# A change to a kernel

A Trainium2 kernel in Tile. Each change is traced through the code before it is run; then its result is given, and at the end why.

## The inputs

From the reference program:

~~~python
D_MODEL = 1024
BATCH = 1
SEQ = 256
DEPTH = 1
GRID_W = 64
D_MIX = D_MODEL
HEAD_DIM = 64
N_Q_HEADS = 8
N_KV_HEADS = 2
GQA_GROUP = N_Q_HEADS // N_KV_HEADS
ATTN_W = N_Q_HEADS * HEAD_DIM
KV_W = N_KV_HEADS * HEAD_DIM
LRU_W = D_MIX - ATTN_W
LRU_BLOCKS = 8
LRU_BW = LRU_W // LRU_BLOCKS
LRU_C = 8.0
CONV_W = 4
CONV_PAD_L = 2
ROPE_THETA = 10000.0
ROPE_HALF = HEAD_DIM // 2
Q_BLOCK = 128
N_EXPERTS = 32
TOP_K = 4
D_FF = D_MODEL
SWIGLU_ALPHA = 1.702
SWIGLU_LIMIT = 7.0
MOE_BLOCK = 256
NORM_EPS = 1e-5
IN_W = ATTN_W + 2 * KV_W + 2 * LRU_W
kernel_name = 'hybrid_attn_rglru_moe_encoder'
_drawn_inputs = setup_inputs
def setup_inputs(seed: int = 0) -> dict:
    key = jax.random.key(seed)
    ks = jax.random.split(key, 32)
    f32 = jnp.float32
    L = DEPTH
    def nrm(k, shape, fan_in):
        return jax.random.normal(k, shape, f32) * (fan_in ** -0.5)
    def gain(k, shape):
        return 1.0 + 0.05 * jax.random.normal(k, shape, f32)
    def bias(k, shape, s=0.01):
        return s * jax.random.normal(k, shape, f32)
    u = jax.random.uniform(ks[10], (L, 2, LRU_W), f32, minval=0.9, maxval=0.999)
    sgm = u ** (1.0 / LRU_C)
    lru_lam = jnp.log(sgm) - jnp.log1p(-sgm)
    return {
        'x': jax.random.normal(ks[0], (BATCH, SEQ, D_MODEL), f32),
        'norm1_g': gain(ks[1], (L, D_MODEL)),
        'w_in': nrm(ks[2], (L, D_MODEL, IN_W), D_MODEL),
        'q_norm_g': gain(ks[3], (L, HEAD_DIM)),
        'k_norm_g': gain(ks[4], (L, HEAD_DIM)),
        'conv_w': nrm(ks[5], (L, CONV_W, LRU_W), CONV_W),
        'conv_b': bias(ks[6], (L, LRU_W)),
        'lru_wa': nrm(ks[7], (L, 2, LRU_BLOCKS, LRU_BW, LRU_BW), LRU_BW),
        'lru_ba': bias(ks[8], (L, 2, LRU_W), 0.1),
        'lru_wi': nrm(ks[9], (L, 2, LRU_BLOCKS, LRU_BW, LRU_BW), LRU_BW),
        'lru_bi': bias(ks[11], (L, 2, LRU_W), 0.1),
        'lru_lam': lru_lam,
        'attn_out_g': gain(ks[12], (L, ATTN_W)),
        'lru_out_g': gain(ks[13], (L, LRU_W)),
        'w_out': nrm(ks[14], (L, D_MIX, D_MODEL), D_MIX),
        'norm2_g': gain(ks[15], (L, D_MODEL)),
        'w_router': nrm(ks[16], (L, D_MODEL, N_EXPERTS), D_MODEL),
        'b_router': bias(ks[17], (L, N_EXPERTS)),
        'w_gate': nrm(ks[18], (L, N_EXPERTS, D_MODEL, D_FF), D_MODEL),
        'b_gate': bias(ks[19], (L, N_EXPERTS, D_FF)),
        'w_up': nrm(ks[20], (L, N_EXPERTS, D_MODEL, D_FF), D_MODEL),
        'b_up': bias(ks[21], (L, N_EXPERTS, D_FF)),
        'w_down': nrm(ks[22], (L, N_EXPERTS, D_FF, D_MODEL), D_FF),
        'b_down': bias(ks[23], (L, N_EXPERTS, D_MODEL)),
        'final_g': gain(ks[24], (D_MODEL,)),
    }
def setup_inputs(seed=0):
    import zlib
    import numpy as np
    out = dict(_drawn_inputs(seed))
    spreads = {}
    factors = {'b_gate': 8.0, 'b_up': 23.963, 'b_down': 8.0}
    for name, (base, spread) in spreads.items():
        noise = np.random.default_rng([zlib.crc32(name.encode()), seed]).standard_normal(out[name].shape)
        drawn = base * np.exp(spread * noise) if base else spread * noise
        out[name] = __import__('jax').numpy.asarray(drawn.astype(out[name].dtype))
    for name, factor in factors.items():
        out[name] = (out[name] * factor).astype(out[name].dtype)
    return out
~~~

## The kernel

This version passes the check below. Parts that the changes do not touch are left out, as marked.

~~~python
import math
from contextlib import ExitStack
import numpy as np
import concourse.bass as bass
import concourse.tile as tile
from concourse import mybir
from concourse.masks import make_identity
F32 = mybir.dt.float32
BF = mybir.dt.bfloat16
I32 = mybir.dt.int32
F32R = mybir.dt.float32r
AF = mybir.ActivationFunctionType
OP = mybir.AluOpType
AX = mybir.AxisListType
PSUM = bass.MemoryType.PSUM
ET = mybir.EngineType
D = 1024
T = 256
NT = T // 128
KC = D // 128
NH = 8
NKV = 2
HD = 64
LW = 512
LC = LW // 128
E = 32
TOPK = 4
FF = 1024
IN_W = 1792
GRID_W = 64
RING = 20
LIMIT = 7.0
ALPHA = 1.702
def rope_table():
    m = HD // 4
    inv = np.float32(10000.0) ** (-np.arange(m, dtype=np.float32) / np.float32(m))
    tok = np.arange(T)
    pos = np.stack([tok // GRID_W, tok % GRID_W], 1).astype(np.float32)
    ang = (pos[:, :, None] * inv[None, None, :].astype(np.float32)).astype(np.float32)
    cs = np.stack([np.cos(ang), np.sin(ang)], 1).astype(np.float32)
    return np.ascontiguousarray(np.repeat(cs[:, :, :, None, :], 2, axis=3).reshape(T, 2, HD))
COLS = [("norm1_g", 8), ("conv_w", 16), ("conv_b", 4), ("lru_ba", 8), ("lru_bi", 8), ("lru_lam", 8),
        ("norm2_g", 8), ("attn_out_g", 4), ("lru_out_g", 4)]
OFF = {n: sum(c for _, c in COLS[:i]) for i, (n, _) in enumerate(COLS)}
NCOL = sum(c for _, c in COLS)
def packs(a):
    cols = np.concatenate([np.asarray(a[n]).reshape(c, 128) for n, c in COLS]).T
    rope = rope_table().reshape(NT, 128, 2 * HD).transpose(1, 0, 2).reshape(128, -1)
    heads = [np.broadcast_to(np.asarray(a[n]).reshape(1, HD), (128, HD)) for n in ("q_norm_g", "k_norm_g")]
    lru = [np.asarray(a[n])[0].reshape(2, LC, 2, 64, 64).transpose(2, 3, 0, 1, 4).reshape(128, -1)
           for n in ("lru_wa", "lru_wi")]
    wr = np.asarray(a["w_router"])[0].reshape(KC, 128, E).transpose(1, 0, 2).reshape(128, -1)
    br = np.broadcast_to(np.asarray(a["b_router"]).reshape(1, E), (128, E))
    return {"pack_a": np.ascontiguousarray(cols),
            "pack_b": np.ascontiguousarray(np.concatenate([rope] + heads + lru, 1)),
            "pack_c": np.ascontiguousarray(np.concatenate([wr, br], 1))}
def bc(ap, shape):
    return ap.to_broadcast(shape)
def body(ctx, tc, A, out):
    nc = tc.nc
    V, S, G, PE = nc.vector, nc.scalar, nc.gpsimd, nc.tensor
    ring = ctx.enter_context(tc.tile_pool(name="ring", bufs=RING))
    cst = ctx.enter_context(tc.tile_pool(name="cst", bufs=1))
    fctx = ExitStack()
    fr = fctx.enter_context(tc.tile_pool(name="fr", bufs=1))
    ctx.enter_context(tc.manual_schedule())
    def slot(shape, dt=F32):
        return ring.tile(shape, dt, name="w", tag="w")
    prm = cst.tile([128, NCOL], F32, name="prm")
    nc.sync.dma_start(prm, A["pack_a"])
    x1 = cst.tile([128, NT, D], F32, name="x1")
    x_d = A["x"][0].rearrange("(t p) d -> p t d", p=128)
    for t in range(NT):
        nc.sync.dma_start(x1[:, t, :], x_d[:, t, :])
    w_in_d = A["w_in"][0].rearrange("(k p) n -> p k n", p=128)
    wi = {}
    def load_w_in(i, parts=1):
        wi[i] = slot([128, KC, 256])
        n = KC // parts
        for j in range(parts):
            nc.sync.dma_start(wi[i][:, j * n:(j + 1) * n, :], w_in_d[:, j * n:(j + 1) * n, i * 256:(i + 1) * 256])
    load_w_in(3, 2)
    load_w_in(4)
    wrb = fr.tile([128, KC + 1, E], F32, name="wrb")
    wr, br = wrb[:, 0:KC], wrb[:, KC]
    scr = slot([128, NT, D])
    b3 = cst.tile([96, 2, FF], BF, name="b3")
    ident = cst.tile([128, 128], F32, name="ident")
    make_identity(nc, ident)
    eps = cst.tile([128, 1], F32, name="eps")
    V.memset(eps, 1e-5)
    magic = cst.tile([128, 20], I32, name="magic")
    V.memset(magic, 0x5F3759DF)
    ones = fr.tile([128, 128], F32, name="ones")
    V.memset(ones, 1.0)
    upper = fr.tile([128, 128], F32, name="upper")
    rstd2 = cst.tile([128, NT, 1], F32, name="rstd2")
    iota = cst.tile([128, 4, 64], F32, name="iota")
    emask = cst.tile([96, E], BF, name="emask")
    e4 = fr.tile([96, E], F32, name="e4")
    def late_constants():
        G.memset(upper, 1.0)
        G.affine_select(out=upper, in_=upper, pattern=[[1, 128]], compare_op=OP.is_gt, fill=0.0,
                        base=0, channel_multiplier=-1)
        G.iota(iota, pattern=[[1, 256]], base=1, channel_multiplier=0, allow_small_or_imprecise_dtypes=True)
        G.tensor_tensor(e4, ident[0:96, 0:32], ident[0:96, 32:64], OP.add)
        G.tensor_tensor(emask, e4, ident[0:96, 64:96], OP.add)
        G.tensor_tensor(wr, wr, bc(pcols("norm2_g", KC)[:, :, None], [128, KC, E]), OP.mult)
    pos = cst.tile([128, NT, E], F32, name="pos")
    gates = cst.tile([128, NT, E], F32, name="gates")
    cnti = cst.tile([1, E], I32, name="cnti")
    def pcol(nm, i=0):
        return prm[:, OFF[nm] + i: OFF[nm] + i + 1]
    def pcols(nm, n, i=0):
        return prm[:, OFF[nm] + i: OFF[nm] + i + n]
    def rsqrt(pool, ss, n, scale, eps):
        v = pool.tile([128, n], F32, name=f"rs_v{n}")
        y = pool.tile([128, n], F32, name=f"rs_y{n}", bufs=4 if n < 20 else 1)
        q = pool.tile([128, n], F32, name=f"rs_q{n}")
        V.tensor_scalar(v, ss, scale, eps, op0=OP.mult, op1=OP.add)
        yi = y.bitcast(I32)
        V.tensor_scalar(yi, v.bitcast(I32), 1, None, op0=OP.logical_shift_right)
# ... lines 123 to 132 left out
    def prefetch(n):
        for _ in range(n):
            m, e, c = plan.pop(0)
            s = slot([128, 2, D])
            if (m, e, c) == (2, E - 1, 3):
                for k in range(2):
                    nc.sync.dma_start(s[:, k], srcs[m][e, c][:, k])
            else:
                nc.sync.dma_start(s, w_out_d[c] if m == "o" else srcs[m][e, c])
            loaded[m, e, c] = s
    def weights(m, e):
        while (m, e, 3) not in loaded:
            prefetch(1)
        return [loaded.pop((m, e, c)) for c in range(4)]
    gs = cst.tile([128, NT, 1], F32, name="gs")
# ... lines 148 to 151 left out
def front(tc, outer, A, g):
    nc = tc.nc
    V, S, G, PE = nc.vector, nc.scalar, nc.gpsimd, nc.tensor
# ... lines 155 to 159 left out
    scr, wr, br, b3 = g["scr"], g["wr"], g["br"], g["b3"]
    pos, gates, cnti, upper = g["pos"], g["gates"], g["cnti"], g["upper"]
    eps, rstd2 = g["eps"], g["rstd2"]
    fr = g["fr"]
    with g["fctx"] as ctx:
        pctx = ctx.enter_context(ExitStack())
        pp = pctx.enter_context(tc.tile_pool(name="pf", bufs=8, space=PSUM))
        def ps(shape, dt=F32):
            return pp.tile(shape, dt, name="ps", tag="ps")
# ... lines 169 to 171 left out
        pkb = fr.tile([128, 384 + 4 * LC * 64], F32, name="pkb")
# ... lines 173 to 176 left out
        load_w_in(2)
        load_w_in(0)
        ss1 = fr.tile([128, NT], F32, name="ss1")
        xT = slot([128, KC, T])
        xH = slot([128, KC, T], F32R)
        xL = slot([128, KC, T], F32R)
        S.activation(ss1, ones[:, 0:NT], AF.Square)
        lam = pcols("lru_lam", 8)
        cc = fr.tile([128, 8], F32, name="cc")
        cch = fr.tile([128, 8], F32, name="cch")
        e1 = fr.tile([128, 8], F32, name="e1")
        e2 = fr.tile([128, 8], F32, name="e2")
        e3 = fr.tile([128, 8], F32, name="e3")
        S.activation(e1, lam, AF.Abs)
        S.activation(e1, e1, AF.Exp, scale=-1.0)
        V.tensor_scalar(e2, e1, 2.0, None, op0=OP.add)
        V.reciprocal(e2, e2)
        V.tensor_tensor(e1, e1, e2, OP.mult)
        V.tensor_tensor(e2, e1, e1, OP.mult)
        V.tensor_scalar(e3, e2, 1.0 / 17, 1.0 / 15, op0=OP.mult, op1=OP.add)
        for n in (13, 11, 9):
            V.tensor_tensor(e3, e3, e2, OP.mult)
            V.tensor_scalar(e3, e3, 1.0 / n, None, op0=OP.add)
        for t in range(NT):
            S.activation(scr[:, t, :], x1[:, t, :], AF.Square, accum_out=ss1[:, t:t + 1])
        xu = fr.tile([128, LC, 260], F32, name="xu", tag="xu")
        xc = fr.tile([128, LC, T], F32, name="xc", tag="xc")
        G.memset(xu[:, :, 0:2], 0.0)
        G.memset(xu[:, :, 258:260], 0.0)
        def x_trans(t):
            r = []
            for kg in range(2):
                p = ps([128, 4, 128])
                for k in range(4):
                    kk = kg * 4 + k
                    PE.transpose(p[:, k, :], x1[:, t, kk * 128:(kk + 1) * 128], ident)
                r.append(p)
            return r
        px = x_trans(0)
        px += x_trans(1)
        for i, p in enumerate(px):
            t, kg = i // 2, i % 2
            qd = (slice(None), slice(kg * 4, kg * 4 + 4), slice(t * 128, (t + 1) * 128))
            V.tensor_tensor(xT[qd], p, bc(pcols("norm1_g", 4, kg * 4)[:, :, None], [128, 4, 128]), OP.mult)
            S.activation(xH[qd], xT[qd], AF.Copy)
            G.tensor_tensor(xL[qd], xT[qd], xH[qd].bitcast(F32), OP.subtract)
        rstd1 = rsqrt(fr, ss1, NT, 1.0 / D, 1e-5)
        for n in (7, 5, 3, 1):
            V.tensor_tensor(e3, e3, e2, OP.mult)
            V.tensor_scalar(e3, e3, 1.0 / n, None, op0=OP.add)
        V.scalar_tensor_tensor(e3, e3, -8.0, e1, op0=OP.mult, op1=OP.mult)
        V.tensor_scalar(e2, lam, 0.0, 4.0, op0=OP.min, op1=OP.mult)
        V.tensor_tensor(cc, e3, e2, OP.add)
        V.tensor_scalar(cch, cc, 0.5, None, op0=OP.mult)
        hb = fr.tile([128, 16], F32, name="hb")
        V.tensor_scalar(hb, pcols("lru_ba", 16), 0.5, None, op0=OP.mult)
        rbc = fr.tile([128, T], F32, name="rbc")
        wh, wl = {}, {}
        def split_high(i, eng=None):
            wh[i] = slot([128, KC, 256], F32R)
            if eng is None:
                S.activation(wh[i], wi[i], AF.Copy)
            else:
                eng.tensor_copy(wh[i], wi[i])
        def split_low(i, eng):
            wl[i] = slot([128, KC, 256], F32R)
            eng.tensor_tensor(wl[i], wi[i], wh[i].bitcast(F32), OP.subtract)
        def proj_channel(i, h):
            p = ps([128, T])
            cs = slice(h * 128, (h + 1) * 128)
            if i not in wh:
                for k in range(KC):
                    PE.matmul(p, lhsT=wi[i][:, k, cs], rhs=xT[:, k, :], start=k == 0, stop=k == KC - 1)
                return p
            proj_high(p, i, h)
            proj_low(p, i, h)
            return p
        def proj_high(p, i, h):
            cs = slice(h * 128, (h + 1) * 128)
            for k in range(KC):
                PE.matmul(p, lhsT=wh[i][:, k, cs], rhs=xH[:, k, :], start=k == 0, stop=False)
                PE.matmul(p, lhsT=wh[i][:, k, cs], rhs=xL[:, k, :], start=False, stop=False)
        def proj_low(p, i, h):
            cs = slice(h * 128, (h + 1) * 128)
            for k in range(KC):
                PE.matmul(p, lhsT=wl[i][:, k, cs], rhs=xH[:, k, :], start=False, stop=k == KC - 1)
        def conv_tap(c, p):
            V.tensor_tensor(xu[:, c, 2:2 + T], p, rbc, OP.mult)
            S.activation(xc[:, c, :], xu[:, c, 0:T], AF.Identity, scale=pcol("conv_w", c),
                         bias=pcol("conv_b", c))
        def conv_sum(c):
            for j in range(1, 4):
                V.scalar_tensor_tensor(xc[:, c, :], xu[:, c, j:j + T], pcol("conv_w", j * LC + c),
                                       xc[:, c, :], op0=OP.mult, op1=OP.add)
        TH = slot([128, 2, LC, T])
        TI = slot([128, 2, LC, T])
        AA = slot([128, 2, LC, T])
        def gates_z(c, d):
            p = ps([128, 2, T])
            for kd_ in range(2):
                for n in range(2):
                    sl = slice(n * 64, n * 64 + 64)
                    PE.matmul(p[sl, kd_, :], lhsT=wg[sl, kd_, d, c, :], rhs=xc[sl, c, :], start=True, stop=True)
            return p
        def gates_act(c, d, p):
            j = d * LC + c
            S.activation(TH[:, d, c, :], p[:, 0, :], AF.Tanh, scale=0.5, bias=hb[:, j:j + 1])
            S.activation(TI[:, d, c, :], p[:, 1, :], AF.Tanh, scale=0.5, bias=hb[:, 8 + j:9 + j])
            S.activation(AA[:, d, c, :], TH[:, d, c, :], AF.Exp, scale=cc[:, j:j + 1], bias=cc[:, j:j + 1])
            S.activation(TH[:, d, c, :], TH[:, d, c, :], AF.Tanh, scale=cch[:, j:j + 1], bias=cch[:, j:j + 1])
        def gates_ti(c):
            V.scalar_tensor_tensor(TI[:, :, c, :], TI[:, :, c, :], 1.0, bc(xc[:, c:c + 1, :], [128, 2, T]),
                                   op0=OP.add, op1=OP.mult)
# ... lines 290 to 294 left out
        split_low(4, G)
        S.activation(rbc, pb.rearrange("p a b -> p (a b)"), AF.Copy)
        load_w_in(1)
        load_w_in(5)
# ... lines 299 to 322 left out
        tq = fr.tile([128, NT, 2, HD], F32, name="tq")
# ... lines 324 to 331 left out
        def proj_token(i):
            p = ps([128, NT, 256])
            for t in range(NT):
                ts = slice(t * 128, (t + 1) * 128)
                for k in range(KC):
                    PE.matmul(p[:, t, :], lhsT=xL[:, k, ts], rhs=wh[i][:, k, :], start=k == 0, stop=False)
                    PE.matmul(p[:, t, :], lhsT=xH[:, k, ts], rhs=wh[i][:, k, :], start=False, stop=False)
                for k in range(KC):
                    PE.matmul(p[:, t, :], lhsT=xH[:, k, ts], rhs=wl[i][:, k, :], start=False, stop=k == KC - 1)
            return p
        def head_ss(lo, n, dst):
            for t in range(NT):
                h = hq[:, t, lo:lo + n * HD]
                V.tensor_tensor(rr[:, 0, 0:n * HD], h, h, OP.mult)
                V.tensor_reduce(dst[:, t], rr[:, 0, 0:n * HD].rearrange("p (h d) -> p h d", d=HD),
                                axis=AX.X, op=OP.add)
        gates_act(1, 0, pz[2])
# ... lines 349 to 361 left out
        ssk = fr.tile([128, NT, NKV], F32, name="ssk")
        ssq = fr.tile([128, NT, NH], F32, name="ssq")
        kd = fr.tile([128, NT, NKV, 2, HD], F32, name="kd", tag="kd")
# ... lines 365 to 380 left out
        def rope_ss(t):
            h = hq[:, t, 256:512]
            V.tensor_tensor(rr[:, 0], h, h, OP.mult)
            V.tensor_reduce(ssq[:, t, 4:8], rr[:, 0].rearrange("p (h d) -> p h d", d=HD), axis=AX.X, op=OP.add)
        def rope_q(i, eng, t0=None):
            lo = i * 256
            w = rp if i == 0 else rr[:, 1:3]
            for t in range(NT) if t0 is None else (t0,):
                src = hq[:, t, lo:lo + 256].rearrange("p (h d) -> p h d", d=HD)
                a, b = w[:, 0], w[:, 1]
                for x_, u in ((a, 0), (b, 1)):
                    eng.tensor_tensor(x_.rearrange("p (h d) -> p h d", d=HD), src,
                                      bc(tq[:, t, u:u + 1, :], [128, 4, HD]), OP.mult)
                a4 = a.rearrange("p (g f i) -> p g f i", f=2, i=16)
                b4 = b.rearrange("p (g f i) -> p g f i", f=2, i=16)
                o4 = hq[:, t, lo:lo + 256].rearrange("p (g f i) -> p g f i", f=2, i=16)
                eng.tensor_tensor(o4[:, :, 0, :], a4[:, :, 0, :], b4[:, :, 1, :], OP.subtract)
                eng.tensor_tensor(o4[:, :, 1, :], a4[:, :, 1, :], b4[:, :, 0, :], OP.add)
        gg = slot([128, 2, LC, T])
        gx, gt = gg[:, 0], gg[:, 1]
        def gate_evac(h, pg):
            for c in range(2):
                V.tensor_tensor(gx[:, 2 * h + c, :], pg[c], rbc, OP.mult)
        def gate_gelu(h, eng):
            cs = slice(2 * h, 2 * h + 2)
            S.activation(gt[:, cs], gx[:, cs], AF.Square)
            eng.tensor_scalar(gt[:, cs], gt[:, cs], 0.044715, 1.0, op0=OP.mult, op1=OP.add)
            eng.tensor_tensor(gt[:, cs], gt[:, cs], gx[:, cs], OP.mult)
            S.activation(gt[:, cs], gt[:, cs], AF.Tanh, scale=math.sqrt(2.0 / math.pi))
        qT = fr.tile([128, 4, T], F32, name="qT", tag="xu")
        kT = fr.tile([128, NKV, T], F32, name="kT")
        def k_trans():
            p = ps([128, NKV, NT, 128])
            for v in range(NKV):
                for t in range(NT):
                    PE.transpose(p[:, v, t, :], kd[:, t, v].rearrange("p u d -> p (u d)"), ident)
            S.activation(kT.rearrange("p a b -> p (a b)"), p.rearrange("p v a b -> p (v a b)"), AF.Copy)
        def q_trans(t):
            p = ps([128, 4, 128])
            for j in range(4):
                PE.transpose(p[:, j, :], hq[:, t, j * 128:(j + 1) * 128], ident)
            S.activation(qT[:, :, t * 128:(t + 1) * 128], p, AF.Copy)
        at = pkb[:, 384:896].rearrange("p (c q) -> p c q", c=LC)
        mx = fr.tile([128, NT, 8], F32, name="mx")
        sm = fr.tile([128, NT, 8], F32, name="sm")
        ssa = fr.tile([128, NT], F32, name="ssa")
        mT = slot([128, KC, T])
        pso = {}
        def scores(t, v):
            pv = [ps([128, 2, T]) for _ in range(2)]
            for jj in range(2):
                for u in range(2):
                    sl = slice(u * 64, u * 64 + 64)
                    PE.matmul(pv[u][:, jj, :], lhsT=qT[sl, 2 * v + jj, t * 128:(t + 1) * 128],
                              rhs=kT[sl, v, :], start=True, stop=True)
            return pv
        def score_exp(t, v, pv):
            for u in range(2):
                V.tensor_reduce(mx[:, t, 4 * v + u:4 * v + u + 3:2], pv[u], axis=AX.X, op=OP.max)
            hs = slice(4 * v, 4 * v + 4)
            f = rq[:, t * 8 + 4 * v:t * 8 + 4 * v + 4]
            V.scalar_tensor_tensor(mx[:, t, hs], mx[:, t, hs], -1.0, f, op0=OP.mult, op1=OP.mult)
            pb = slot([128, 2, 4, T])
            for h in range(4):
                hh = 4 * v + h
                S.activation(pb[:, 0, h, :], pv[h % 2][:, h // 2, :], AF.Exp, scale=f[:, h:h + 1],
                             bias=mx[:, t, hh:hh + 1], accum_out=sm[:, t, hh:hh + 1])
            return pb
        def normalize(t, v, pb):
            hs = slice(4 * v, 4 * v + 4)
            V.reciprocal(sm[:, t, hs], sm[:, t, hs])
            if t == 1:
                G.tensor_tensor(pb[:, 0], pb[:, 0], bc(sm[:, t, hs, None], [128, 4, T]), OP.mult)
                return
            for h in range(4):
                V.tensor_scalar(pb[:, 0, h, :], pb[:, 0, h, :], sm[:, t, 4 * v + h:4 * v + h + 1], None, op0=OP.mult)
        def p_trans(pb):
            pr = pb[:, 0]
            pT = pb[:, 1].rearrange("p h (kc q) -> p h kc q", kc=2)
            for hh in range(2):
                p = ps([128, 2, 2, 128])
                for h2 in range(2):
                    for kc in range(2):
                        PE.transpose(p[:, h2, kc, :], pr[:, hh * 2 + h2, kc * 128:(kc + 1) * 128], ident)
                S.activation(pT[:, 2 * hh:2 * hh + 2], p, AF.Copy)
        def attend(t, v, pb):
            if t not in pso:
                pso[t] = ps([128, 4, 128]) if t == 0 else pt_([128, 4, 128], "pu", 1)
            po = pso[t]
            pT = pb[:, 1].rearrange("p h (kc q) -> p h kc q", kc=2)
            for c in range(2):
                for kc in range(2):
                    for h2 in range(2):
                        PE.matmul(po[h2 * 64:h2 * 64 + 64, 2 * v + c, :],
                                  lhsT=hq[:, kc, 640 + v * 64:640 + v * 64 + 64],
                                  rhs=pT[:, c * 2 + h2, kc, :], start=kc == 0, stop=kc == 1)
        def attend_end(t):
            po = pso[t]
            V.tensor_tensor(mT[:, 0:4, t * 128:(t + 1) * 128], po,
                            bc(pcols("attn_out_g", 4)[:, :, None], [128, 4, 128]), OP.mult)
            S.activation(at, po, AF.Square)
        def attend_sum():
            at1 = fr.tile([128, 128], F32, name="at1")
            V.tensor_reduce(at1, at.rearrange("p c q -> p q c"), axis=AX.X, op=OP.add)
            return at1
        def attend_ss(t, at1):
            p = ps([128, 1]) if t == 0 else pt_([128, 1], "pg", 1)
            PE.matmul(p, lhsT=at1, rhs=ones[:, 0:1], start=True, stop=True)
            V.tensor_copy(ssa[:, t:t + 1], p)
        bl = {}
        def bias_load(h):
            bl[h] = fr.tile([32, FF], F32, name="bl", tag=("xc", "xu")[h])
            nc.gpsimd.dma_start(bl[h], A[("b_gate", "b_up")[h]][0])
        def bias_split(h, i):
            b = bl[h]
            if i == 0:
                S.activation(b3[0:32, h], b, AF.Copy)
                G.tensor_tensor(b, b, b3[0:32, h], OP.subtract)
            elif i == 1:
                b2 = fr.tile([32, FF], BF, name="b2", tag="kd")
                S.activation(b2, b, AF.Copy)
                G.tensor_tensor(b, b, b2, OP.subtract)
                S.activation(b3[32:64, h], b2, AF.Copy)
            else:
                S.activation(b3[64:96, h], b, AF.Copy)
        def lru_mix(d):
            if d == 0:
                V.scalar_tensor_tensor(TH[:, d], AA[:, d], 1.0, TH[:, d], op0=OP.add, op1=OP.mult)
                V.tensor_tensor(TI[:, d], TI[:, d], TH[:, d], OP.mult)
            else:
                G.tensor_tensor(TI[:, d], TI[:, d], TH[:, d], OP.mult)
                G.tensor_tensor(TH[:, d], AA[:, d], TI[:, d], OP.mult)
                G.tensor_tensor(TI[:, d], TI[:, d], TH[:, d], OP.add)
        def lru_scan(d):
            for c in range(LC):
                a, b, o = AA[:, d, c, :], TI[:, d, c, :], TH[:, d, c, :]
                if d == 1:
                    a, b, o = a[:, ::-1], b[:, ::-1], o[:, ::-1]
                V.tensor_tensor_scan(o, a, b, 0.0, op0=OP.mult, op1=OP.add)
# ... lines 520 to 523 left out
            V.tensor_scalar(hq[:, t, 0:256], pq[0][:, t, :], rstd1[:, t:t + 1], None, op0=OP.mult)
        head_ss(0, 4, ssq[:, :, 0:4])
        rope_q(0, G)
        k_trans()
        gates_ti(2)
        gates_ti(3)
        for d in range(2):
            S.activation(TH[:, d], TH[:, d], AF.Sqrt, scale=-1.0)
        S.activation(e1, e1, AF.Tanh)
        for t in range(NT):
            V.tensor_scalar(hq[:, t, 256:512], pq[1][:, t, :], rstd1[:, t:t + 1], None, op0=OP.mult)
            rope_ss(t)
            rope_q(1, V, t)
        rq = rsqrt(fr, ssq.rearrange("p a b -> p (a b)"), NT * NH, 1.0 / HD, 1e-6)
        pg0 = [proj_channel(5, c) for c in range(2)]
        q_trans(0)
        ps00, ps01 = scores(0, 0), scores(0, 1)
        lru_mix(1)
        pb00 = score_exp(0, 0, ps00)
        pb01 = score_exp(0, 1, ps01)
        q_trans(1)
        prefetch(2)
        pg1 = [proj_channel(6, c) for c in range(2)]
        prefetch(2)
        gate_evac(0, pg0)
        gate_gelu(0, G)
        bias_load(0)
        g["late_constants"]()
        normalize(0, 0, pb00)
        lru_mix(0)
        normalize(0, 1, pb01)
        lru_scan(0)
        lru_scan(1)
        G.tensor_tensor(TH[:, 0], TH[:, 0], TH[:, 1], OP.add)
        gate_evac(1, pg1)
        p_trans(pb00)
        p_trans(pb01)
        gate_gelu(1, V)
        ps10 = scores(1, 0)
        attend(0, 0, pb00)
        attend(0, 1, pb01)
        ps11 = scores(1, 1)
        prefetch(2)
        pb10 = score_exp(1, 0, ps10)
        attend_end(0)
        pb11 = score_exp(1, 1, ps11)
        at0 = attend_sum()
        V.scalar_tensor_tensor(gx, gt, 1.0, gx, op0=OP.add, op1=OP.mult)
        V.scalar_tensor_tensor(gx, TH[:, 0], 0.25, gx, op0=OP.mult, op1=OP.mult)
        for c in range(LC):
            S.activation(mT[:, LC + c, :], gx[:, c, :], AF.Copy, scale=pcol("lru_out_g", c))
        prefetch(3)
        S.activation(gt, gx, AF.Square)
        normalize(1, 0, pb10)
        normalize(1, 1, pb11)
        bias_load(1)
        gs1 = fr.tile([128, T], F32, name="gs1")
        V.tensor_reduce(gs1, gt.rearrange("p c q -> p q c"), axis=AX.X, op=OP.add)
        prefetch(1)
        wo = weights("o", 0)
        ssl = fr.tile([128, NT], F32, name="ssl")
        def out_proj(p, half, t, d):
            for k in range(4):
                kk = half * 4 + k
                PE.matmul(p, lhsT=mT[:, kk, t * 128:(t + 1) * 128],
                          rhs=wo[kk // 2][:, kk % 2, d * 512:(d + 1) * 512], start=k == 0, stop=k == 3)
            return p
        def out_add(p, rs, t, d):
            xs = x1[:, t, d * 512:(d + 1) * 512]
            V.scalar_tensor_tensor(xs, p, rs, xs, op0=OP.mult, op1=OP.add)
        def rms(ss, n):
            S.activation(ss, ss, AF.Sqrt, scale=1.0 / n, bias=eps)
            V.reciprocal(ss, ss)
        ss2 = fr.tile([128, NT, 2], F32, name="ss2")
        pa0 = [out_proj(ps([128, 512]), 0, 0, d) for d in range(2)]
        attend_ss(0, at0)
        rms(ssa[:, 0:1], LW)
        bias_split(0, 0)
        for d in range(2):
            out_add(pa0[d], ssa[:, 0:1], 0, d)
        pl0 = [out_proj(ps([128, 512]), 1, 0, d) for d in range(2)]
        pl_ = ps([128, NT])
        for t in range(NT):
            PE.matmul(pl_[:, t:t + 1], lhsT=gs1[:, t * 128:(t + 1) * 128], rhs=ones[:, 0:1], start=True, stop=True)
        V.tensor_copy(ssl, pl_)
        rms(ssl, LW)
        p_trans(pb10)
        p_trans(pb11)
        bias_split(0, 1)
        def x2_sq(t, d):
            S.activation(pkb[:, 896:1408], x1[:, t, d * 512:(d + 1) * 512], AF.Square,
                         accum_out=ss2[:, t, d:d + 1])
        def x2_eps(t):
            V.tensor_scalar(ss2[:, t, 0:1], ss2[:, t, 0:1], 1.0 / D, 1e-5, op0=OP.mult, op1=OP.add)
        for d in range(2):
            out_add(pl0[d], ssl[:, 0:1], 0, d)
            x2_sq(0, d)
        x2_eps(0)
        bias_split(1, 0)
        pctx.close()
        pa_ = outer.enter_context(tc.tile_pool(name="pa", bufs=1, space=PSUM))
        pe_ = outer.enter_context(tc.tile_pool(name="pe", bufs=1, space=PSUM))
        def pt_(shape, tag="pt", bufs=2):
            return pe_.tile(shape, F32, name=tag, tag=tag, bufs=bufs)
        acc = [[pa_.tile([128, 512], F32, name=f"acc{t}{d}") for d in range(2)] for t in range(NT)]
        g["psum"].update(ps=pt_, acc=acc)
        def x2_trans(t, kg):
            p = pt_([128, 4, 128])
            for k in range(4):
                kk = kg * 4 + k
                PE.transpose(p[:, k, :], x1[:, t, kk * 128:(kk + 1) * 128], ident)
            return p
        def x2_evac(p, t, kg):
            V.tensor_copy(x2T[:, kg * 4:kg * 4 + 4, t * 128:(t + 1) * 128], p)
        def x2_rstd(t):
            S.activation(rstd2[:, t], ss2[:, t, 1:2], AF.Sqrt, scale=1.0 / D, bias=ss2[:, t, 0:1])
            V.reciprocal(rstd2[:, t], rstd2[:, t])
        lg = fr.tile([128, NT, E], F32, name="lg")
        m8 = fr.tile([128, NT, 8], F32, name="m8")
        sel = fr.tile([128, NT, E], F32, name="sel")
        eq = fr.tile([128, NT, E], F32, name="eq")
        pre = fr.tile([128, NT, E], F32, name="pre")
        need = fr.tile([128, NT, 1], F32, name="need")
        def logits(t, kg):
            for k in range(4 * kg, 4 * kg + 4):
                PE.matmul(pl[:, t, :], lhsT=x2T[:, k, t * 128:(t + 1) * 128], rhs=wr[:, k, :],
                          start=k == 0, stop=k == KC - 1)
        def choose(t):
            V.scalar_tensor_tensor(lg[:, t], pl[:, t], rstd2[:, t], br, op0=OP.mult, op1=OP.add)
            V.max(out=m8[:, t], in_=lg[:, t])
            thr = bc(m8[:, t, TOPK - 1:TOPK], [128, E])
            V.tensor_tensor(sel[:, t], lg[:, t], thr, OP.is_gt)
            V.tensor_tensor(eq[:, t], lg[:, t], thr, OP.is_equal)
            V.tensor_reduce(need[:, t], sel[:, t], axis=AX.X, op=OP.add)
            V.tensor_tensor_scan(pre[:, t], ones[:, 0:E], eq[:, t], need[:, t], op0=OP.mult, op1=OP.add)
            V.scalar_tensor_tensor(eq[:, t], pre[:, t], float(TOPK), eq[:, t], op0=OP.is_le, op1=OP.mult)
            V.tensor_tensor(sel[:, t], sel[:, t], eq[:, t], OP.add)
        def open_acc(t, d):
            PE.matmul(acc[t][d], lhsT=ident, rhs=x1[:, t, d * 512:(d + 1) * 512], start=True, stop=False)
# ... lines 663 to 676 left out
        x2T = slot([128, KC, T])
        for kg in range(2):
            x2_evac(x2_trans(0, kg), 0, kg)
        pa1 = out_proj(acc[0][1], 0, 1, 0)
        out_add(pa1, ssa[:, 1:2], 1, 0)
        x2_sq(1, 0)
        x2_eps(1)
        bias_split(1, 2)
        pl = pt_([128, NT, E], "pg", 1)
        for kg in range(2):
            logits(0, kg)
        choose(0)
        pa1 = out_proj(acc[0][0], 0, 1, 1)
        px = x2_trans(1, 0)
        S.activation(x2T[:, 0:4, 128:256], px, AF.Copy)
        out_add(pa1, ssa[:, 1:2], 1, 1)
        x2_sq(1, 1)
        logits(1, 0)
        px = x2_trans(1, 1)
        x2_evac(px, 1, 1)
        x2_rstd(1)
        open_acc(1, 1)
        logits(1, 1)
        pk = pt_([128, NT, E], "pu", 1)
        PE.matmul(pk[:, 0], lhsT=upper, rhs=sel[:, 0], start=True, stop=True)
        PE.matmul(pk[:, 1], lhsT=ones, rhs=sel[:, 0], start=True, stop=False)
        open_acc(0, 1)
        open_acc(1, 0)
        choose(1)
        PE.matmul(pk[:, 1], lhsT=upper, rhs=sel[:, 1], start=False, stop=True)
        pc = pt_([1, E])
        for t in range(NT):
            PE.matmul(pc, lhsT=ones[:, 0:1], rhs=sel[:, t], start=t == 0, stop=t == NT - 1)
        open_acc(0, 0)
        V.scalar_tensor_tensor(pos, pk, 1.0, sel, op0=OP.add, op1=OP.mult)
        V.tensor_copy(cnti, pc)
        nm = fr.tile([128, NT, 1], F32, name="nm")
        G.tensor_scalar(nm, m8[:, :, 0:1], -1.0, None, op0=OP.mult)
        for t in range(NT):
            S.activation(gates[:, t], lg[:, t], AF.Exp, bias=nm[:, t, :])
        G.tensor_tensor(gates, gates, sel, OP.mult)
def experts(tc, A, out, g):
    nc = tc.nc
    V, S, G, PE = nc.vector, nc.scalar, nc.gpsimd, nc.tensor
    slot, x1, pos, gates, rstd2 = g["slot"], g["x1"], g["pos"], g["gates"], g["rstd2"]
    ident, iota, emask, b3, cnti = g["ident"], g["iota"], g["emask"], g["b3"], g["cnti"]
    pcols, rsqrt, weights = g["pcols"], g["rsqrt"], g["weights"]
    with ExitStack() as ctx:
        wk = ctx.enter_context(tc.tile_pool(name="wk", bufs=1))
        ps, acc = g["psum"]["ps"], g["psum"]["acc"]
        go = [wk.tile([128, 512], F32, name=f"go{b}") for b in range(3)]
        Y = [wk.tile([128, 512], F32, name=f"Y{d}") for d in range(2)]
        xo = wk.tile([128, KC, 64], F32, name="xo")
        gTo = wk.tile([128, NT, 128], F32, name="gTo")
        n2 = bc(pcols("norm2_g", KC).rearrange("p (h c) -> p c h", h=2)[:, :, :, None], [128, 4, 2, 64])
        ssf = wk.tile([128, NT, 2], F32, name="ssf")
        def pick(eng, dst, e, b, weight):
            for t in range(NT):
                eng.tensor_scalar(dst[:, t], iota[:, b], pos[:, t, e:e + 1], weight[:, t], op0=OP.is_equal, op1=OP.mult)
        def select(e, b):
            sr = wk.tile([128, NT, 64], F32, name="sro" if b else "sr")
            pick(V, sr, e, b, rstd2)
            return sr
        def gather(sl):
            p = ps([128, 512])
            for t in range(NT):
                for h in range(2):
                    PE.matmul(p[h * 64:h * 64 + 64, :], lhsT=sl[:, t, :], rhs=x1[:, t, h * 512:(h + 1) * 512],
                              start=t == 0, stop=t == NT - 1)
            xr = wk.tile([128, 512], F32, name="sg", tag="sg")
            S.activation(xr, p, AF.Copy)
            return xr
        def gather_trans(xr, dst):
            p = ps([128, 4, 2, 64])
            for c in range(4):
                PE.transpose(p[:, c].rearrange("p a b -> p (a b)"), xr[:, c * 128:(c + 1) * 128], ident)
            V.tensor_tensor(dst.rearrange("p (h c) s -> p c h s", h=2), p, n2, OP.mult)
        def ffn1(w, xT, e, which, tag="pu"):
            p = ps([128, 512], tag, 1)
            for h in range(2):
                PE.matmul(p[h * 64:h * 64 + 64, :], lhsT=bc(emask[:, e:e + 1], [96, 64]),
                          rhs=b3[:, which, h * 512:(h + 1) * 512], start=True, stop=False)
            for k in range(KC):
                for h in range(2):
                    PE.matmul(p[h * 64:h * 64 + 64, :], lhsT=xT[:, k, :],
                              rhs=w[k // 2][:, k % 2, h * 512:(h + 1) * 512], start=False, stop=k == KC - 1)
            return p
        def act_gate(p, gp):
            sg = wk.tile([128, 512], F32, name="sg", tag="sg")
            V.tensor_scalar(gp, p, LIMIT, None, op0=OP.min)
            S.activation(sg, gp, AF.Sigmoid, scale=ALPHA)
            V.tensor_tensor(gp, gp, sg, OP.mult)
        def act_up(p, gp):
            u = wk.tile([128, 512], F32, name="sg", tag="sg")
            V.tensor_scalar(u, p, LIMIT, -LIMIT, op0=OP.min, op1=OP.max)
            V.scalar_tensor_tensor(gp, u, 1.0, gp, op0=OP.add, op1=OP.mult)
        def h_trans(h, hT):
            p = ps([128, 4, 128])
            for c in range(4):
                PE.transpose(p[:, c, :], h[:, c * 128:(c + 1) * 128], ident)
            S.activation(hT, p.rearrange("p a b -> p (a b)"), AF.Copy)
        def ffn2(w, hT, flip):
            p = ps([128, 512], "pu", 1)
            for j in range(KC):
                hf, c = j // 4, j % 4
                for q in range(2):
                    d = q ^ flip
                    PE.matmul(p[q * 64:q * 64 + 64, :], lhsT=hT[:, c * 128 + hf * 64:c * 128 + hf * 64 + 64],
                              rhs=w[j // 2][:, j % 2, d * 512:(d + 1) * 512], start=j == 0, stop=j == KC - 1)
            return p
        def overflow(cnt, fn, b=1):
            with tc.If(cnt > 64 * b, preferred_fallthrough_block=False):
                fn(b)
                if b < 3:
                    overflow(cnt, fn, b + 1)
        def combine(e):
            gd = wk.tile([128, NT, 2, 2, 64], F32, name="gd", tag="gd")
            for u in range(2):
                for d in range(2):
                    pick(G, gd[:, :, d, u ^ d, :], e - 1 + u, 0, gates[:, :, e - 1 + u:e + u])
            return gd
        def pair_weights(gd):
            p = ps([128, NT, 2, 128])
            for t in range(NT):
                for d in range(2):
                    PE.transpose(p[:, t, d, :], gd[:, t, d].rearrange("p a b -> p (a b)"), ident)
            gT = wk.tile([128, NT, 2, 128], F32, name="gT")
            S.activation(gT, p, AF.Copy)
            return gT
        def add_b_down():
            bs = slot([E, D + T])
            bd, gts = bs[:, 0:D], bs[:, D:].rearrange("p (t q) -> p t q", t=NT)
            nc.gpsimd.dma_start(bd, A["b_down"][0])
            p = ps([E, NT, 128])
            for t in range(NT):
                PE.transpose(p[:, t, :], gates[:, t, :], ident)
            V.tensor_copy(gts, p)
            for t in range(NT):
                for d in range(2):
                    PE.matmul(acc[t][d], lhsT=gts[:, t, :], rhs=bd[:, d * 512:(d + 1) * 512], start=False, stop=False)
        st = {}
        gs = g["gs"]
        def gate_norm():
            V.tensor_reduce(gs, gates, axis=AX.X, op=OP.add)
            V.reciprocal(gs, gs)
            V.tensor_tensor(gates, gates, bc(gs, [128, NT, E]), OP.mult)
        def pair_scatter(gT, last):
            for t in range(NT):
                for d in range(2):
                    PE.matmul(acc[t][d], lhsT=gT[:, t, d, :], rhs=Y[d], start=False, stop=last)
        def one_weights(gT, eng, e, b):
            gdo = wk.tile([128, NT, 2, 64], F32, name="sg", tag="sg")
            for u in range(2):
                pick(eng, gdo[:, :, u], e, b, gates[:, :, e:e + 1])
            p = ps([128, NT, 128])
            for t in range(NT):
                PE.transpose(p[:, t, :], gdo[:, t].rearrange("p a b -> p (a b)"), ident)
            S.activation(gT, p, AF.Copy)
        def one_scatter(gT, y, last):
            for t in range(NT):
                for d in range(2):
                    hs = slice(d * 64, d * 64 + 64)
                    PE.matmul(acc[t][d], lhsT=gT[hs, t, :], rhs=y[hs, :], start=False, stop=last)
        def ov_gate(e, wg):
            def fn(b):
                gather_trans(gather(select(e, b)), xo)
                act_gate(ffn1(wg, xo, e, 0), go[b - 1])
            return fn
        def ov_up(e, wu):
            def fn(b):
                gather_trans(gather(select(e, b)), xo)
                act_up(ffn1(wu, xo, e, 1), go[b - 1])
                h_trans(go[b - 1], go[b - 1])
            return fn
        def ov_out(e, wd):
            def fn(b):
                one_weights(gTo, V, e, b)
                S.activation(go[b - 1], ffn2(wd, go[b - 1], 0), AF.Copy)
                one_scatter(gTo, go[b - 1], False)
            return fn
        sl = select(0, 0)
        xT = wk.tile([128, KC, 64], F32, name="xT")
        gather_trans(gather(sl), xT)
        gate_norm()
        S.activation(ssf[:, 0, 0:1], gs[:, 0], AF.Sigmoid)
        for e in range(E):
            last = e == E - 1
            wg, wu, wd = weights(0, e), weights(1, e), weights(2, e)
            cnt = nc.values_load(cnti[:, e:e + 1], engines=(ET.PE, ET.DVE, ET.Activation), min_val=0, max_val=T)
            gp = wk.tile([128, 512], F32, name="gp")
            if e % 2 == 1 and not last:
                gd = combine(e)
            if not last:
                sl = select(e + 1, 0)
                overflow(cnt, ov_gate(e, wg))
            pg = ffn1(wg, xT, e, 0, "pg")
            if not last:
                overflow(cnt, ov_up(e, wu))
            act_gate(pg, gp)
            act_up(ffn1(wu, xT, e, 1), gp)
            if e >= E - 2:
                g1 = wk.tile([128, NT, 128], F32, name="g1")
                one_weights(g1, G, e, 0)
            elif e % 2 == 1:
                gT = pair_weights(gd)
            if not last:
                xr = gather(sl)
            hT = wk.tile([128, 512], F32, name="gd", tag="gd")
            h_trans(gp, hT)
            if not last:
                xT = wk.tile([128, KC, 64], F32, name="xT")
                gather_trans(xr, xT)
                overflow(cnt, ov_out(e, wd))
            else:
                overflow(cnt, ov_gate(e, wg))
                overflow(cnt, ov_up(e, wu))
            if e % 2 == 0 and e > 0:
                pair_scatter(gT, False)
            if e == 2:
                add_b_down()
            if e < E - 2:
                py = ffn2(wd, hT, e % 2)
                for q in range(2):
                    S.activation(Y[q ^ (e % 2)][q * 64:q * 64 + 64, :], py[q * 64:q * 64 + 64, :], AF.Copy)
            else:
                S.activation(Y[e % 2], ffn2(wd, hT, 0), AF.Copy)
            if e == E - 2:
                one_scatter(g1, Y[0], False)
                fgs = slot([128, NT, D])
                fgb, fgrow = fgs[:, 0], fgs[0:KC, 1, 0:128]
                nc.gpsimd.dma_start(fgrow, A["final_g"].rearrange("(n p) -> n p", p=128))
                for h in range(2):
                    p = ps([128, 4, 128])
                    for c in range(4):
                        k = h * 4 + c
                        PE.matmul(p[:, c, :], lhsT=bc(ident[0:KC, k:k + 1], [KC, 128]), rhs=fgrow,
                                  start=True, stop=True)
                    V.tensor_copy(fgb[:, h * 512:(h + 1) * 512], p.rearrange("p a b -> p (a b)"))
        S.activation(ssf[:, 0, 0:1], gs[:, 0], AF.Sqrt)
        overflow(cnt, ov_out(E - 1, wd))
        one_scatter(g1, Y[1], True)
        res, dump = slot([128, NT, D]), slot([128, NT, D])
        o_d = out[0].rearrange("(t p) d -> t p d", p=128)
        for t in range(NT):
            for d in range(2):
                S.activation(dump[:, t, d * 512:(d + 1) * 512], acc[t][d], AF.Square, accum_out=ssf[:, t, d:d + 1])
                V.tensor_tensor(res[:, t, d * 512:(d + 1) * 512], acc[t][d], fgb[:, d * 512:(d + 1) * 512], OP.mult)
            V.tensor_tensor(ssf[:, t, 0:1], ssf[:, t, 0:1], ssf[:, t, 1:2], OP.add)
            S.activation(ssf[:, t, 0:1], ssf[:, t, 0:1], AF.Sqrt, scale=1.0 / D, bias=g["eps"])
            V.reciprocal(ssf[:, t, 0:1], ssf[:, t, 0:1])
            V.tensor_scalar(res[:, t, 0:512], res[:, t, 0:512], ssf[:, t, 0:1], None, op0=OP.mult)
            S.activation(res[:, t, 512:D], res[:, t, 512:D], AF.Copy, scale=ssf[:, t, 0:1])
            nc.sync.dma_start(o_d[t], res[:, t, :])
_INS = ["x", "w_in", "w_out", "w_gate", "b_gate", "w_up", "b_up", "w_down", "b_down", "final_g"]
def build(tc, A, out):
    with ExitStack() as ctx:
        body(ctx, tc, A, out)
def kernel(**inputs):
    import concourse.bacc as _bacc
# ... lines 936 to 940 left out
    for name, a in src.items():
        a = np.ascontiguousarray(a)
        arrays[f"in_{name}_dram"] = a
        A[name] = nc.dram_tensor(f"in_{name}_dram", a.shape, mybir.dt.from_np(a.dtype), kind="ExternalInput").ap()
    out = nc.dram_tensor("out_0_dram", (1, T, D), F32, kind="ExternalOutput").ap()
# ... lines 946 to 950 left out
~~~

## The check

Each version is built for the chip and then run in the instruction-level simulator with its race detector on. The run must end, and the outputs must be finite and agree with the reference within bounds. A version can fail by a data race, a semaphore race, a deadlock, NaN or inf, wrong values, a read of memory that it has not written, or a refusal by the build. The simulator fills memory that was never written with NaN and refuses most reads of bytes that still belong to an earlier tile. Tile gives a tile its slot at its first write; tiles of one tag take their slots in the order in which the code first writes them, while other ready work may be reordered; a deadlock over slots is found when the kernel is built.

## Change 1, to the kernel above

~~~diff
--- before.py
+++ after.py
@@ -28,7 +28,7 @@
 FF = 1024
 IN_W = 1792
 GRID_W = 64
-RING = 20
+RING = 21
 LIMIT = 7.0
 ALPHA = 1.702
 def rope_table():
@@ -230,7 +230,7 @@
         V.tensor_scalar(cch, cc, 0.5, None, op0=OP.mult)
         hb = fr.tile([128, 16], F32, name="hb")
         V.tensor_scalar(hb, pcols("lru_ba", 16), 0.5, None, op0=OP.mult)
-        rbc = fr.tile([128, T], F32, name="rbc")
+        rbc = fr.tile([128, T], F32, name="rbc", tag="rbc")
         wh, wl = {}, {}
         def split_high(i, eng=None):
             wh[i] = slot([128, KC, 256], F32R)
@@ -577,7 +577,7 @@
         normalize(1, 0, pb10)
         normalize(1, 1, pb11)
         bias_load(1)
-        gs1 = fr.tile([128, T], F32, name="gs1")
+        gs1 = fr.tile([128, T], F32, name="rbc", tag="rbc")
         V.tensor_reduce(gs1, gt.rearrange("p c q -> p q c"), axis=AX.X, op=OP.add)
         prefetch(1)
         wo = weights("o", 0)
@@ -730,12 +730,12 @@
         gTo = wk.tile([128, NT, 128], F32, name="gTo")
         n2 = bc(pcols("norm2_g", KC).rearrange("p (h c) -> p c h", h=2)[:, :, :, None], [128, 4, 2, 64])
         ssf = wk.tile([128, NT, 2], F32, name="ssf")
-        def pick(eng, dst, e, b, weight):
+        def pick(dst, e, b, weight):
             for t in range(NT):
-                eng.tensor_scalar(dst[:, t], iota[:, b], pos[:, t, e:e + 1], weight[:, t], op0=OP.is_equal, op1=OP.mult)
+                V.tensor_scalar(dst[:, t], iota[:, b], pos[:, t, e:e + 1], weight[:, t], op0=OP.is_equal, op1=OP.mult)
         def select(e, b):
             sr = wk.tile([128, NT, 64], F32, name="sro" if b else "sr")
-            pick(V, sr, e, b, rstd2)
+            pick(sr, e, b, rstd2)
             return sr
         def gather(sl):
             p = ps([128, 512])
@@ -793,7 +793,7 @@
             gd = wk.tile([128, NT, 2, 2, 64], F32, name="gd", tag="gd")
             for u in range(2):
                 for d in range(2):
-                    pick(G, gd[:, :, d, u ^ d, :], e - 1 + u, 0, gates[:, :, e - 1 + u:e + u])
+                    pick(gd[:, :, d, u ^ d, :], e - 1 + u, 0, gates[:, :, e - 1 + u:e + u])
             return gd
         def pair_weights(gd):
             p = ps([128, NT, 2, 128])
@@ -824,10 +824,12 @@
             for t in range(NT):
                 for d in range(2):
                     PE.matmul(acc[t][d], lhsT=gT[:, t, d, :], rhs=Y[d], start=False, stop=last)
-        def one_weights(gT, eng, e, b):
-            gdo = wk.tile([128, NT, 2, 64], F32, name="sg", tag="sg")
+        def one_pick(e, b, tag):
+            gdo = wk.tile([128, NT, 2, 64], F32, name=tag, tag=tag)
             for u in range(2):
-                pick(eng, gdo[:, :, u], e, b, gates[:, :, e:e + 1])
+                pick(gdo[:, :, u], e, b, gates[:, :, e:e + 1])
+            return gdo
+        def one_weights(gT, gdo):
             p = ps([128, NT, 128])
             for t in range(NT):
                 PE.transpose(p[:, t, :], gdo[:, t].rearrange("p a b -> p (a b)"), ident)
@@ -850,7 +852,7 @@
             return fn
         def ov_out(e, wd):
             def fn(b):
-                one_weights(gTo, V, e, b)
+                one_weights(gTo, one_pick(e, b, "sg"))
                 S.activation(go[b - 1], ffn2(wd, go[b - 1], 0), AF.Copy)
                 one_scatter(gTo, go[b - 1], False)
             return fn
@@ -864,7 +866,9 @@
             wg, wu, wd = weights(0, e), weights(1, e), weights(2, e)
             cnt = nc.values_load(cnti[:, e:e + 1], engines=(ET.PE, ET.DVE, ET.Activation), min_val=0, max_val=T)
             gp = wk.tile([128, 512], F32, name="gp")
-            if e % 2 == 1 and not last:
+            if e >= E - 2:
+                gd = one_pick(e, 0, "gd")
+            elif e % 2 == 1:
                 gd = combine(e)
             if not last:
                 sl = select(e + 1, 0)
@@ -876,7 +880,7 @@
             act_up(ffn1(wu, xT, e, 1), gp)
             if e >= E - 2:
                 g1 = wk.tile([128, NT, 128], F32, name="g1")
-                one_weights(g1, G, e, 0)
+                one_weights(g1, gd)
             elif e % 2 == 1:
                 gT = pair_weights(gd)
             if not last:
~~~

### Trace

1. The diff, hunk by hunk.
 - `RING = 20` becomes 21: pool `ring`, tag `w`, one more slot per partition.
 - `rbc` gets the explicit tag `rbc` in pool `fr`, shape [128, 256] F32.
 - `gs1`, also [128, 256] F32, loses its own storage and takes tag `rbc`, bufs=1.
 - `pick` loses its `eng` parameter; every pick runs on `V`. `select` follows.
 - `combine` calls the new `pick`, so its eight `tensor_scalar` move from `G` to `V`.
 - `one_weights(gT, eng, e, b)` splits into `one_pick(e, b, tag)` and `one_weights(gT, gdo)`.
 - `ov_out` calls `one_pick(e, b, "sg")`.
 - In the expert loop, e = 30 and 31 run `one_pick(e, 0, "gd")` early; the other odd e run `combine`.
 - The later `one_weights(g1, gd)` reads that early tile.

2. Does 21 slots fit? The largest slot shapes, such as [128, 2, 1024] and [128, 2, 4, 256] F32, are 8192 bytes, so the ring takes 21 * 8192 = 172032. Printed `cst`, rounded up to 32 bytes: prm 288, x1 8192, b3 4096, ident 512, eps 32, magic 96, rstd2 32, iota 1024, emask 64, pos 256, gates 256, cnti 128, gs 32. That is 15008, and the subtotal is 187040. The Trainium skill's SBUF page gives 224 KiB active less 16 KiB of descriptor scratch, about 208 KiB, or 212992 bytes. That leaves 25952 for `fr`, and later for `wk`.

3. `wk` in bytes: go 3 * 2048 = 6144, Y 4096, xo 2048, gTo 1024, ssf 32, sr 512, sro 512, sg 2048, gd 2048, gT 2048, xT 2048, gp 2048, g1 1024. The sum is 25632, and 320 bytes remain. `one_pick` adds no tag here: its 2 * 2 * 64 * 4 = 1024 bytes sit inside the 2048 of `gd` or `sg`. `wk` opens after `with g["fctx"]` has closed `fr`, so the two do not add.

4. `fr`, printed tiles: wrb 1152, ones 512, upper 512, e4 128, pkb 5632, ss1 32, five 32-byte columns 160, xu 4160, xc 4096, hb 64, rbc 1024, tq 1024, ssk 32, ssq 64, kd 2048, kT 2048, mx 64, sm 64, ssa 32, at1 512, ssl 32, ss2 32, lg/sel/eq/pre 1024, m8 64, need 32, nm 32. That sums to 24576. `rsqrt` for n = 2 takes 2 * 32 + 4 * 32 = 192, for n = 16 it takes 2 * 64 + 4 * 64 = 384, and a possible n = 4 for the keys takes 192. The total is 25344, 608 below the room. A separate `gs1` of 1024 would give 26368, over the room, so the shared tag is what makes the 21st slot fit.
 The homes of `hq`, `rr` and `rp` are in lines left out. At 6144 + 3072 + 2048 bytes they could not all be in `fr` with the old ring either: the old room was 25952 + 8192 = 34144, while 26368 + 11264 = 37632. At least some live in ring slots. The exact total cannot be formed; no printed line exceeds the limit.

5. Is `rbc` still needed when `gs1` takes its bytes? The writer is `S.activation(rbc, pb.rearrange(...), AF.Copy)`. Printed readers are `V.tensor_tensor(xu[:, c, 2:2 + T], p, rbc, OP.mult)` in `conv_tap`, and `V.tensor_tensor(gx[:, 2 * h + c, :], pg[c], rbc, OP.mult)` in `gate_evac`. The last printed call is `gate_evac(1, pg1)`, before `p_trans(pb00)`. `gs1` is first written by `V.tensor_reduce(gs1, ...)`, after `bias_load(1)`. Every `gate_evac` call is above it in the code, and the later printed code names no `rbc`. The `conv_tap` calls are in omitted lines, but `xc`, which they fill, is read by `gates_ti(3)` and its tag is reused by `bias_load(0)`, both well before. The reuse waits for release of the old tile, whose readers depend on nothing made from `gs1`. No cycle arises.

6. Are `gs1`'s own readers intact? `PE.matmul(pl_[:, t:t + 1], lhsT=gs1[:, t * 128:(t + 1) * 128], ...)` for t = 0 and 1 reads columns 0..255, all written by the reduce. Nothing asks for tag `rbc` again in the printed lines.

7. Can the longer ring make a wait circular? Slot requests now find 21 slots rather than 20, a looser condition. The order in `plan` and the first writes is unchanged. The extra slot lets sync-queue loads run one tile further ahead. Reads of `wg`, `wu`, `wd` inside the `If` blocks are still accesses of the same tiles, so release waits for them as before.

8. Tag `gd` (one buffer), first trips. At e = 0 only `hT(0)` uses it: `h_trans` writes and `ffn2(wd, hT, 0)` reads. At e = 1 `combine(1)` writes `gd`, now on `V`, after PE has finished reading `hT(0)`. Does that block PE? `ffn2(0)` needs `hT(0)`, `wd` and a `pu` bank; the `pu` bank was drained by `act_up(0)`, which sits earlier on `V`, or in the overflow block by the copy on `S` in `ov_out`, also earlier in the code. So `V` waits for work whose needs are already issued. Then come `select(2)`, `ffn1(1)`, `act_gate`, `act_up`, `pair_weights(gd)`, and `hT(1)` takes the buffer after PE's transposes. Middle trip e = 15 is identical.

9. Last trips. e = 29: `combine(29)`, `gT = pair_weights(gd)` for 28 and 29, then `hT(29)`, `ffn2`. e = 30: the `if e >= E - 2` arm writes `gd` through `one_pick(30, 0, "gd")` once `ffn2(29)` has read `hT(29)`; `one_weights(g1, gd)` transposes it; then `hT(30)`. `pair_scatter(gT, False)` still uses `gT` of 29, since no new `gT` is made. `one_scatter(g1, Y[0], False)` follows. e = 31: `one_pick(31, 0, "gd")` waits for `ffn2(30)`; the second `g1` waits for that scatter's reads. `one_scatter(g1, Y[1], True)` closes. Could an overflow block overwrite `gd` before it is read at e = 30? `ov_gate` and `ov_up` use `sro`, `sg`, `xo`, `go` only, and `ov_out` picks into `sg`. No.

10. Coverage and operands of `one_pick`: `gdo[:, :, u]` is [128, 2, 64]; u = 0 and 1 with t = 0 and 1 fill all 256 columns that `gdo[:, t]`, read as [128, 128], transposes. `weight[:, t]` is `gates[:, t, e:e+1]`, [128, 1] F32, the same dtype as `pos[:, t, e:e + 1]`, as the Trainium skill's Vector page asks of two pointer scalars. One tensor input, all SBUF, partitions start at 0.

11. Does any pick read `gates` too early? `gate_norm()` writes them before the loop on `V`, and the first `combine` is at e = 1. A same-engine read after write still needs a wait, and Tile supplies the semaphores here. `cnt` is loaded for PE, DVE and Activation; the `fn(b)` bodies use exactly those, and `ov_out` still picks on `V`.

12. Arity: `pick` is called with four arguments in `select`, `combine` and `one_pick`; `one_weights` with two in both places. No caller keeps `eng`. PSUM tags, bank use and start/stop flags are untouched.

13. Weighing. Order, coverage and lifetimes close on printed lines. The values are the same products computed on another engine. What remains is space: 320 bytes of margin in `wk` and about 608 in `fr` under the stated assumptions, with some allocations unseen. The riskiest new access is `gs1` in the bytes of `rbc`, closed by `gate_evac(1, pg1)` standing before `V.tensor_reduce(gs1, ...)`. The forecast is a pass, with a refusal for lack of space as the main alternative.

Verdict before the run: it passes the check (chance of passing: 87 in 100).

### Result

The version passed the check.

## Why change 1 passed

A near version was refused by the build:

~~~text
ValueError: Not enough space for pool "fr" with 25.75 kb per partition, max_allocated=0 in MemoryType.SB. There was 25.1875 kb per partition left
  Pool allocated at kernel.py:65
  line 947, in kernel: build(tc, A, out)
  line 932, in build: with ExitStack() as ctx:
~~~

From that version to this one (the hunks that bear on the fault; 6 others are left out):

~~~diff
--- before.py
+++ after.py
@@ -231,5 +231,5 @@
         hb = fr.tile([128, 16], F32, name="hb")
         V.tensor_scalar(hb, pcols("lru_ba", 16), 0.5, None, op0=OP.mult)
-        rbc = fr.tile([128, T], F32, name="rbc")
+        rbc = fr.tile([128, T], F32, name="rbc", tag="rbc")
         wh, wl = {}, {}
         def split_high(i, eng=None):
@@ -578,5 +578,5 @@
         normalize(1, 1, pb11)
         bias_load(1)
-        gs1 = fr.tile([128, T], F32, name="gs1")
+        gs1 = fr.tile([128, T], F32, name="rbc", tag="rbc")
         V.tensor_reduce(gs1, gt.rearrange("p c q -> p q c"), axis=AX.X, op=OP.add)
         prefetch(1)
~~~

With `RING = 21` the ring takes another 8192 bytes per partition, so `fr` must shrink. The near version already had 21 slots and kept `rbc` and `gs1` apart. The build refused it: `fr` wanted 25.75 kb, 26368 bytes, and 25.1875 kb, 25792 bytes, was left, a shortfall of 576. The `fr` tiles as step 4 counts them, its guessed 192 bytes for the keys included, add up with a separate `gs1` to exactly 26368. `gs1 = fr.tile([128, T], F32, name="rbc", tag="rbc")` removes 1024 and gives 25344, which leaves 448. The size limit comes from the message; that tiles of one tag share their slots is Tile's rule.

The sharing is sound because the last printed reader of `rbc`, in `gate_evac(1, pg1)`, precedes `V.tensor_reduce(gs1, ...)` in the code. Tile makes the new tile wait for the old one's accesses, and no reader of `rbc` depends on `gs1`. The early `one_pick(e, 0, "gd")` also holds: `one_weights(g1, gd)` reads it before `hT` takes that tag again, and the overflow blocks use `sg`.

On a chip. No chip run of this version is shown, and a pass in the simulator leaves that open.

The trace in hindsight. The forecast was right. Step 4 decided it: its 26368 with a separate `gs1` matches the message's 25.75 kb exactly, and its 25344 is that less the 1024 of `gs1`; step 5 closed the lifetime. Step 2's "That leaves 25952" is false: 25792 was left, so 160 bytes lie outside its printed sum. Hence step 4's "608 below the room" should be 448, its "old room was 25952 + 8192 = 34144" should be 33984, and step 3's "320 bytes remain" should be 160, if `wk` gets the same room. Step 13 repeats 320 and 608. Steps 4 and 5 partly rested on left-out lines. The exact match settles that `hq`, `rr` and `rp` add nothing to `fr`, and that the guessed 192 for the keys is there. The pass settles that `wk` fits too.

To carry over. When a pool gains a slot, add up in bytes every pool that must fit in the remaining space. When two tiles are merged under one tag to pay for it, find the old tile's last reader before the new tile's first write and check that it needs nothing from the new tile.
